# A change to a kernel

A Trainium2 kernel in Tile. Each change is traced through the code before it is run; then its result is given, and at the end why.

## The inputs

From the reference program:

~~~python
D_MODEL = 1024
BATCH = 1
SEQ = 1024
DEPTH = 2
PLE_DIM = 256
N_EVEN = (DEPTH + 1) // 2
N_ODD = DEPTH // 2
A_WIDTH = D_MODEL // 2
A_GROUPS = 4
A_GROUP_DIM = A_WIDTH // A_GROUPS
A_CHUNK = 128
B_HEADS = 4
B_HEAD_DIM = (D_MODEL // 2) // B_HEADS
B_WIDTH = B_HEADS * B_HEAD_DIM
B_CONV = 4
B_CHUNK = 64
C_HEADS = 8
C_HEAD_DIM = D_MODEL // (2 * C_HEADS)
C_VALUE_DIM = 2 * C_HEAD_DIM
Q_BLOCK = 128
D_FF = 4 * D_MODEL
EVEN_IN = 2 * A_WIDTH + 4 * B_WIDTH + 2 * B_HEADS
NORM_EPS = 1e-6
RES_SCALE = 0.5
kernel_name = 'hybrid_gmlp_gdn_diffattn_trunk'
_drawn_inputs = setup_inputs
def setup_inputs(seed: int = 0) -> dict:
    key = jax.random.key(seed)
    ks = jax.random.split(key, 32)
    f32 = jnp.float32
    def normal(k, shape, scale):
        return jax.random.normal(k, shape, f32) * scale
    def gain(k, shape):
        return 1.0 + 0.1 * jax.random.normal(k, shape, f32)
    dt = jnp.exp(jax.random.uniform(ks[9], (N_EVEN, B_HEADS), f32,
                                    minval=math.log(1e-3), maxval=math.log(1e-1)))
    return {
        'x': normal(ks[0], (BATCH, SEQ, D_MODEL), 1.0),
        'p': normal(ks[1], (DEPTH, BATCH, SEQ, PLE_DIM), 1.0),
        'ln_mix_e': gain(ks[2], (N_EVEN, D_MODEL)),
        'w_in_e': normal(ks[3], (N_EVEN, D_MODEL, EVEN_IN), D_MODEL ** -0.5),
        'gmlp_v_gain': gain(ks[4], (N_EVEN, A_WIDTH)),
        'gmlp_ws': normal(ks[5], (N_EVEN, A_GROUPS, A_CHUNK, A_CHUNK), A_CHUNK ** -0.5),
        'gmlp_bs': gain(ks[6], (N_EVEN, A_GROUPS, A_CHUNK)),
        'gdn_conv': normal(ks[7], (N_EVEN, B_CONV, 3 * B_WIDTH), B_CONV ** -0.5),
        'gdn_a_log': jnp.log(jax.random.uniform(ks[8], (N_EVEN, B_HEADS), f32, minval=1.0, maxval=16.0)),
        'gdn_dt_bias': dt + jnp.log(-jnp.expm1(-dt)),
        'gdn_out_gain': gain(ks[10], (N_EVEN, B_HEAD_DIM)),
        'w_out_e': normal(ks[11], (N_EVEN, A_WIDTH + B_WIDTH, D_MODEL), (A_WIDTH + B_WIDTH) ** -0.5 * RES_SCALE),
        'ln_mix_o': gain(ks[12], (N_ODD, D_MODEL)),
        'w_qkv_o': normal(ks[13], (N_ODD, D_MODEL, 3 * C_HEADS * C_VALUE_DIM), D_MODEL ** -0.5),
        'attn_q_gain': gain(ks[14], (N_ODD, C_HEAD_DIM)),
        'attn_k_gain': gain(ks[15], (N_ODD, C_HEAD_DIM)),
        'diff_lambda': normal(ks[16], (N_ODD, 4, C_HEAD_DIM), 0.1),
        'attn_sub_gain': gain(ks[17], (N_ODD, C_VALUE_DIM)),
        'w_out_o': normal(ks[18], (N_ODD, C_HEADS * C_VALUE_DIM, D_MODEL), (C_HEADS * C_VALUE_DIM) ** -0.5 * RES_SCALE),
        'ln_mlp': gain(ks[19], (DEPTH, D_MODEL)),
        'w_mlp1': normal(ks[20], (DEPTH, D_MODEL, D_FF), D_MODEL ** -0.5),
        'w_mlp2': normal(ks[21], (DEPTH, D_FF, D_MODEL), D_FF ** -0.5 * RES_SCALE),
        'ln_ple': gain(ks[22], (DEPTH, D_MODEL)),
        'w_ple_gate': normal(ks[23], (DEPTH, D_MODEL, D_MODEL), D_MODEL ** -0.5),
        'w_ple_proj': normal(ks[24], (DEPTH, PLE_DIM, D_MODEL), PLE_DIM ** -0.5 * RES_SCALE),
    }
def setup_inputs(seed=0):
    import zlib
    import numpy as np
    out = dict(_drawn_inputs(seed))
    spreads = {}
    factors = {'gmlp_v_gain': 3.496,
     'attn_q_gain': 3.067,
     'attn_k_gain': 3.262,
     'ln_ple': 5.002,
     'diff_lambda': 3.143}
    for name, (base, spread) in spreads.items():
        noise = np.random.default_rng([zlib.crc32(name.encode()), seed]).standard_normal(out[name].shape)
        drawn = base * np.exp(spread * noise) if base else spread * noise
        out[name] = __import__('jax').numpy.asarray(drawn.astype(out[name].dtype))
    for name, factor in factors.items():
        out[name] = (out[name] * factor).astype(out[name].dtype)
    return out
~~~

## The kernel

This version passes the check below. Parts that the changes do not touch are left out, as marked.

~~~python
import functools
import itertools
import math
from contextlib import ExitStack
import concourse.bass as bass
import concourse.tile as tile
from concourse import mybir
from concourse.masks import make_identity
F32 = mybir.dt.float32
F32R = mybir.dt.float32r
AF = mybir.ActivationFunctionType
ALU = mybir.AluOpType
AX = mybir.AxisListType
PSUM = bass.MemoryType.PSUM
DRAM = bass.MemoryType.DRAM
P = 128
D = 1024
S = 1024
KT = D // P
NT = S // P
HT = 512
EPS = 1e-6
TB = 4
RB = 8
AHEAD = 7
WB = 12
EARLY = 3000
LAG = 3
# ... lines 29 to 36 stand in the diff
    def __init__(self, tc):
        self.tc, self.engine = tc, tc.nc.tensor
        self.fill = False
        self.start(0)
    def start(self, lag):
        self.lag, self.last, self.before = lag, None, [None] * lag
        self.floor = None
    def slot(self):
        self.before.append(self.last)
    def behind(self, inst, mark):
        self.tc.add_manual_dep(inst.ins, mark, mybir.DependencyInfo(mybir.DependencyClass.NoSync, mybir.DependencyReason.DATA), reason="order of issue")
    def _next(self, inst):
# ... lines 49 to 53 left out
        if not self.fill:
# ... lines 55 to 57 left out
    def matmul(self, *a, **k):
        self._next(self.engine.matmul(*a, **k))
    def transpose(self, *a, **k):
        self._next(self.engine.transpose(*a, **k))
class Weight:
# ... lines 63 to 72 left out
    def load(self):
        ks = slice(len(self.raws) * self.per, min(self.nk, (len(self.raws) + 1) * self.per))
# ... lines 75 to 78 left out
    def at(self, k, cols=slice(None)):
        return [x[:, k % self.per, cols] for x in self.tiles[k // self.per]]
class Proj:
    def __init__(self, label, srcs, m, units, n, lo_engine=None):
        self.label, self.srcs, self.m, self.units, self.n, self.lo_engine = label, srcs, m, units, n, lo_engine
class Trunk:
    def __init__(self, tc, ctx):
        self.tc, self.nc = tc, tc.nc
        nc = self.nc
        self.cp = ctx.enter_context(tc.tile_pool(name="const", bufs=1))
        self.wp = ctx.enter_context(tc.tile_pool(name="w", bufs=2))
        self.hp = ctx.enter_context(tc.tile_pool(name="hs", bufs=1))
        self.tp = ctx.enter_context(tc.tile_pool(name="tmp", bufs=TB))
        self.sp = ctx.enter_context(tc.tile_pool(name="small", bufs=2))
        self.rp = ctx.enter_context(tc.tile_pool(name="region", bufs=1))
        self.ps = ctx.enter_context(tc.tile_pool(name="ps", bufs=2, space=PSUM))
        self.wide = ("mm",)
        self.dp = ctx.enter_context(tc.tile_pool(name="dram", bufs=1, space=DRAM))
        self.n = self.turn = 0
        self.pe = Ordered(tc)
        self.ident = self.cp.tile([P, P], F32, name="ident")
        make_identity(nc, self.ident)
        self.identr = self.cp.tile([P, P], F32R, name="identr")
        nc.vector.tensor_copy(self.identr, self.ident)
# ... lines 103 to 112 left out
    def tmp(self, cols=HT):
        t = self.tp.tile([P, HT], F32, tag="t", name=self.nm("t"))
        return t if cols == HT else t[:, :cols]
    def slot(self, tag, shape, dt=F32, name="s"):
        return self.rp.tile(shape, dt, tag=tag, name=self.nm(name))
    def aux(self, shape, tag, name):
        return self.ps.tile(shape, F32, tag=tag, name=self.nm(name))
    def mm_ps(self):
        self.turn += 1
        return self.aux([P, HT], self.wide[self.turn % len(self.wide)], "mm")
# ... lines 123 to 133 left out
    def stream(self, projs, first=None):
        def load(j):
            if j < len(projs):
                return Weight(self, projs[j].srcs, KT, projs[j].m, projs[j].lo_engine)
        nxt, later = first or load(0), []
        nxt.split()
        for j, cur in enumerate(projs):
            w, nxt = nxt, load(j + 1)
            for u, after in enumerate(cur.units(w)):
                for f in later:
                    f()
                later = [after] if after else []
                if nxt:
                    nxt.split(min(4, u * 4 // cur.n + 1))
                elif u >= cur.n - 1:
                    while later:
                        later.pop()()
                yield
    def mm3(self, ps, a, b, first, last, more=False):
        mm = functools.partial(self.pe.matmul, skip_group_check=more)
        mm(ps, lhsT=a[0], rhs=b[0], start=first, stop=False)
        mm(ps, lhsT=a[0], rhs=b[1], start=False, stop=False)
        mm(ps, lhsT=a[1], rhs=b[0], start=False, stop=last)
    def new_hs(self):
        self.hs_new = [[None] * KT, [None] * KT]
# ... lines 159 to 162 left out
    def split(self, src, hi, lo, lo_engine=None):
        self.nc.scalar.copy(hi, src)
        (lo_engine or self.nc.vector).tensor_tensor(lo, src, f32(hi), ALU.subtract)
        return hi, lo
    def put_h(self, k, half, h, gain):
        nc = self.nc
        hi, lo = self.hs_parts(half, k)
        nc.scalar.activation(hi, h, AF.Copy, scale=gain)
        nc.vector.scalar_tensor_tensor(lo, h, gain, f32(hi), ALU.mult, ALU.subtract)
        self.hs_new[half][k] = (hi, lo)
    def add_square(self, half, h):
# ... lines 174 to 177 left out
        else:
            sq = self.tmp()
# ... lines 180 to 184 left out
    def rms(self, half, sqs, ms=None, rows=True):
# ... lines 186 to 195 left out
        if rows:
            pb = self.aux_ps()
            for t in range(4):
                self.pe.matmul(pb[:, t * P : (t + 1) * P], lhsT=r[:, t : t + 1].to_broadcast([P, P]), rhs=self.ident, start=True, stop=True)
# ... lines 200 to 202 left out
    def mlp(self, x, x_tags, gain, w1, w2, gain_next, h_dram, p):
# ... lines 204 to 213 left out
        def operands():
            t3 = []
            for k in range(4):
                for m in (k, 4 + k):
                    self.normed(x[1][m], m, 1, gain)
                tt(x12[k], x22[k], x12[k], ALU.subtract)
                t3.append(self.split(x12[k], *self.hs_parts(1, k)))
            t2 = large(("A4", "A5"))
            for k in range(4):
                tt(x11[k], x12[k], x11[k], ALU.add)
                self.split(x11[k], *t2[k])
            t1s = []
            def make_t4():
                for k in range(4):
                    tt(x21[k], x21[k], x11[k], ALU.subtract)
                t4 = [self.split(x21[k], *t) for k, t in enumerate(large((x_tags[1][0], x_tags[0][0])))]
                t1s.extend(tt(self.tmp(), x22[k], x11[k], ALU.subtract) for k in range(4))
# ... lines 231 to 234 left out
            return t3, t2, make_t4, make_t1
# ... lines 236 to 239 left out
        def block(c, r, k):
            out = []
            for i in range(2):
                out.append(self.raw(2, 256))
                r0, c0 = (4 * k + 2 * i) * P, c * 512 + r * 256
                nc.sync.dma_start(out[i], w1[r0 : r0 + 2 * P, c0 : c0 + 256].rearrange("(k p) m -> p k m", p=P))
            return out
        def product(raws, b, ps=None):
# ... lines 248 to 336 left out
        t3, t2, make_t4, make_t1 = operands()
# ... lines 338 to 346 left out
        acc = [[accs[2 * h + m // 4][:, m % 4] for h in range(2)] for m in range(KT)]
# ... lines 348 to 381 left out
        def product2(n, ps=None, beside={}):
# ... lines 383 to 405 left out
        ps = product2(1, beside={8: (1, 0)})
# ... lines 407 to 409 left out
        ps = product2(6)
        for q in range(4):
            tt(u[q], u[q], ps[q], ALU.add)
        ps = product2(5, beside={4: (0, 4), 8: (0, 0), 12: (1, 4)})
# ... lines 414 to 422 left out
        ps = product2(7)
# ... lines 424 to 431 left out
        ps = product2(2)
# ... lines 433 to 461 left out
    def ple(self, pT, acc, wg, wpj, gain_next, h_dram):
        nc = self.nc
        gates = []
        def close():
# ... lines 466 to 472 left out
            t2 = self.tmp()
# ... lines 474 to 542 left out
    def load_x(self, rows, half, gain, h_dram):
# ... lines 544 to 546 left out
        def keep(k, ps):
            xt = self.slot(f"c{k % 4}", [P, HT], F32, "xt")
# ... lines 549 to 599 left out
    def attention(self, w_qkv, w_out, gain_next, h_dram):
# ... lines 601 to 615 left out
        def proj(label, srcs, t2s, evac):
            def units(w):
                for t2 in t2s:
                    ps = self.mm_ps()
                    for i in range(2):
                        h, c = tok(2 * t2 + i)
                        for k in range(KT):
                            self.mm3(ps[:, 256 * i : 256 * (i + 1)], [x[:, c] for x in hs[h][k]], w.at(k), k == 0, k == KT - 1)
                            if k == 3 or (k == 7 and i == 0):
                                yield None
                    yield evac(t2, ps)
            n = 256 // len(srcs)
            return Proj(label, [(ap, i * n) for i, ap in enumerate(srcs)], 256, units, 4 * len(t2s), nc.gpsimd)
        def proj_qk(hd, qk):
            def evac(t2, ps):
# ... lines 631 to 640 left out
                def scale():
# ... lines 642 to 692 left out
        class Block:
# ... lines 694 to 726 left out
            def transpose(me):
                me.aT = []
                for c in range((me.n + HT - 1) // HT):
                    k0, k1 = 4 * c, min(me.b + 1, 4 * c + 4)
                    pt = self.aux([P, HT], "tr", "tr")
                    for k in range(k0, k1):
                        self.pe.transpose(pt[:, (k - k0) * P : (k - k0 + 1) * P], me.lg[0][:, k * P : (k + 1) * P], self.ident)
                    me.aT.append(self.slot(next(aT_tag), [P, HT], F32, "aT"))
                    nc.scalar.copy(me.aT[c][:, : (k1 - k0) * P], pt[:, : (k1 - k0) * P])
            def value(me):
# ... lines 737 to 749 left out
                bs = slice(4 * hf, 4 * hf + 4)
                c0 = self.sp.tile([P, 4], F32, tag="c0", name=self.nm("c0"))
# ... lines 752 to 789 left out
        fill = self.stream(projs)
# ... lines 791 to 847 left out
    def mix_part(self, h, n, w_out, h_dram):
        nc = self.nc
        cols = slice(h * HT, (h + 1) * HT)
        for m in range(KT):
            if m % 2 == 0:
                w = self.weight(w_out[0 : n * P, m * P : (m + 2) * P], n, 256)
            res = self.tmp()
            nc.sync.dma_start(res, h_dram[m, :, cols])
            ps = self.mm_ps()
            for k in range(n):
                self.mm3(ps, w.at(k, slice((m % 2) * P, (m % 2 + 1) * P)), self.mixed[h][k], k == 0, k == n - 1)
# ... lines 859 to 861 left out
            nc.sync.dma_start(h_dram[m, :, cols], res)
    def mix_out(self, h, acc, w_out, h_dram, gain_next, k0=0):
        nc = self.nc
        cols = slice(h * HT, (h + 1) * HT)
        n = KT - k0
        wide = 256 if n == KT else 512
        for m in range(KT):
            ml = m % (wide // P)
            if ml == 0:
                w = self.weight(w_out[k0 * P :, m * P : m * P + wide], n, wide, per=512 // wide)
            a = acc(m)
            nc.sync.dma_start(a, h_dram[m, :, cols])
            ps = self.mm_ps()
            for k in range(n):
                if h == 1 and k0 and (m, k) == (6, 0):
                    self.pe.floor = self.rb_mark
                self.mm3(ps, w.at(k, slice(ml * P, (ml + 1) * P)), self.mixed[h][k0 + k], k == 0, k == n - 1)
                self.pe.floor = None
                if k < n - 1:
                    yield
            nc.vector.tensor_tensor(a, a, ps, ALU.add)
            self.add_square(h, a)
            nc.sync.dma_start(h_dram[m, :, cols], a)
            yield
        self.sqs_last = self.sqs[h]
        if h == 0:
            self.rb[0] = self.rms(0, self.sqs[0])[1]
            self.rb_mark = self.pe.mark
            lows = []
            for m in range(KT):
                a = acc(m)
                inst = nc.vector.scalar_tensor_tensor(a, a, gain_next[:, m : m + 1], self.rb[0], ALU.mult, ALU.mult)
                if m > 1:
                    self.pe.behind(inst, lows[m - 2])
                hi, lo = self.hs_new[0][m] = self.hs_parts(0, m)
                nc.scalar.copy(hi, a)
                lows.append(nc.vector.tensor_tensor(lo, a, f32(hi), ALU.subtract).ins.name)
        yield
# ... lines 900 to 902 left out
    def even_mix(self, first, rows_of_rest, rest_of_x, w_in, ws, bs, conv, a_log, dt_bias, v_gain, o_gain, masks, w_out, gain_next, h_dram):
        nc = self.nc
        NC = NT
        G = 4
        HD = 128
# ... lines 908 to 911 left out
        def carve(shape, i=1):
# ... lines 913 to 915 left out
            assert used[i] <= 512
# ... lines 917 to 924 left out
        self.mixed = [[None] * KT, [None] * KT]
        def rt(t):
            return r[t // 4][:, t % 4 : t % 4 + 1]
        aux = self.aux
        def flat(ap):
            return ap.rearrange("p a b -> p (a b)")
# ... lines 931 to 934 left out
        z_dram = self.dp.tile([NC, P, 512], F32, name="z_dram")
        small = {n: carve([P, NC, G]) for n in ("hb", "beta", "g", "nbe")}
        ba = carve([P, NC, 8])
        eg = carve([P, 3, NC, G])
        ec, dec, etot = eg[:, 0], eg[:, 1], eg[:, 2]
# ... lines 940 to 944 left out
        og = carve([P, HD])
        wT = self.slot("c9", [P, G, P], F32, "wT")
        tails = carve([P, 12, 3])
        state = self.slot("c7", [P, G, HD], F32, "state")
        nc.vector.memset(state, 0.0)
        def gates():
            nc.scalar.activation(nea, nea, AF.Exp)
            nc.scalar.activation(hb, ba[:, :, 0:4], AF.Tanh, scale=0.5)
            nc.vector.tensor_scalar(beta, hb, 0.5, 0.5, ALU.mult, ALU.add)
            nc.vector.tensor_scalar(hb, beta, 0.5, None, ALU.mult)
            y, e = small["nbe"], g
# ... lines 956 to 962 left out
            for i, ms in enumerate(((U,), (V,), (U, V))):
                for m in ms:
                    self.pe.matmul(pg[:, i], lhsT=m, rhs=flat(g), start=m is ms[0], stop=m is ms[-1])
            nc.scalar.activation(eg.rearrange("p a c h -> p a (c h)"), pg, AF.Exp)
            nc.vector.tensor_copy(flat(gsum), pg[:, 0])
            self.split(flat(gsum), flat(gparts[:, 0]), flat(gparts[:, 1]))
            nc.vector.tensor_scalar(flat(nsum), pg[:, 0], -1.0, None, ALU.mult)
        def spatial_weights():
            wsr = self.tmp().rearrange("p (g t) -> p g t", g=G)
            nc.sync.dma_start(wsr, ws.rearrange("g t s -> t g s"))
            pt = aux([P, G, P], "aux", "pws")
            for i in range(G):
                self.pe.transpose(pt[:, i], wsr[:, i], self.ident)
            nc.vector.tensor_tensor(wT, pt, bc(U, G, 1), ALU.mult)
        qkv_lo, z_lo, uv_lo = nc.vector, nc.vector, nc.vector
        qkv, made = {}, set()
        def proj_qkv(i, j, hfs):
            def units(w):
                for hf in hfs:
                    if (i, hf) not in qkv:
                        qkv[i, hf] = self.slot(f"A{i + 3 * hf}", [P, G, HT], F32, "qkv")
                    first = (i, hf, j) == (1, 0, 0)
                    pss = [self.mm_ps() for _ in range(2)] if first else []
                    for k, ml in itertools.product(range(KT), range(2)) if first else ():
                        self.mm3(pss[ml], w.at(k, slice(ml * P, (ml + 1) * P)), hs_first[k], k == 0, k == KT - 1)
                        if k < KT - 1:
                            yield None
                    for ml in range(2):
                        m = i * 4 + j * 2 + ml
                        ps = pss[ml] if first else self.mm_ps()
                        for k in range(0 if first else KT):
                            self.mm3(ps, w.at(k, slice(ml * P, (ml + 1) * P)), hs[hf][k], k == 0, k == KT - 1)
                            if k < KT - 1:
                                yield None
                        cx = self.slot(f"c{10 + m % 2}", [P, 3 + HT], F32, "cx")
                        if hf:
                            nc.vector.tensor_copy(cx[:, 0:3], tails[:, m])
                        else:
                            nc.vector.memset(cx[:, 0:3], 0.0)
                        nc.vector.tensor_tensor(cx[:, 3:], ps, rb[hf], ALU.mult)
                        if not hf:
                            nc.vector.tensor_copy(tails[:, m], cx[:, HT : HT + 3])
                        y = self.tmp()
                        nc.scalar.activation(y, cx[:, 3:], AF.Copy, scale=conv[:, 3, m : m + 1])
                        for tap in range(3):
                            nc.vector.scalar_tensor_tensor(y, cx[:, tap : tap + HT], conv[:, tap, m : m + 1], y, ALU.mult, ALU.add)
                        th = self.tmp()
                        nc.scalar.activation(th, y, AF.Tanh, scale=0.5)
                        nc.vector.scalar_tensor_tensor(qkv[i, hf][:, m % 4], th, 1.0, y, ALU.add, ALU.mult)
                        made.add((i, hf, m % 4))
                        yield None
            c0 = 1024 + i * 512 + j * 256
            return Proj("qkv", [(w_in[:, c0 : c0 + 256], 0)], 256, units, 16 * len(hfs), qkv_lo)
        def proj_tok(label, w, t2, done):
            wide = w.m > 256
            ps = [] if wide else [self.mm_ps()]
            for i in range(2):
                t = 2 * t2 + i
                c = slice((t % 4) * P, (t % 4 + 1) * P)
                if wide:
                    ps.append(self.mm_ps())
                o = ps[i][:, 0:264] if wide else ps[0][:, 256 * i : 256 * (i + 1)]
                for k in range(KT):
                    self.mm3(o, [x[:, c] for x in hs[t // 4][k]], w.at(k), k == 0, k == KT - 1)
                    if k % 2 and (k < 7 or i == 0):
                        yield None
            yield done(ps if wide else [ps[0][:, 0:256], ps[0][:, 256:512]])
        def proj_z(j):
            def units(w):
                for t2 in range(4):
                    def done(ps):
                        z = self.tmp() if j else self.slot(f"c{2 + t2 % 2}", [P, HT], F32, "z")
                        for i in range(2):
                            if j == 0:
                                nc.vector.tensor_scalar(ba[:, 2 * t2 + i], ps[i][:, 256:264], rt(2 * t2 + i), None, ALU.mult)
                            nc.scalar.activation(z[:, i * 256 : (i + 1) * 256], ps[i][:, 0:256], AF.Copy, scale=rt(2 * t2 + i))
                        th = self.tmp() if j else self.slot(f"c{4 + t2 % 2}", [P, HT], F32, "z")
                        nc.scalar.activation(th, z, AF.Tanh, scale=0.5)
                        nc.vector.scalar_tensor_tensor(z, th, 1.0, z, ALU.add, ALU.mult)
# ... lines 1042 to 1076 stand in the diff
                    t = 2 * t2 + i
                    x = gv[:, t].rearrange("p (g d) -> p g d", d=HD)
                    nc.vector.tensor_reduce(mean[:, i], x, AX.X, ALU.add)
                    nc.vector.tensor_scalar(mean[:, i], mean[:, i], 1.0 / HD, None, ALU.mult)
                    nc.gpsimd.tensor_tensor(x, x, bc(mean[:, i], HD), ALU.subtract)
                    sq = self.tmp()
                    nc.scalar.activation(sq, gv[:, t], AF.Square)
                    nc.vector.tensor_reduce(var[:, i], sq.rearrange("p (g d) -> p g d", d=HD), AX.X, ALU.add)
                nc.vector.tensor_scalar(var, var, 1.0 / HD, EPS, ALU.mult, ALU.add)
                rv = self.sp.tile([P, 8], F32, tag="lrv", name=self.nm("rv"))
                nc.gpsimd.tensor_tensor(rv, flat(var), self.mhalf[:, 0:8], ALU.pow)
                for i in range(2):
# ... lines 1089 to 1112 stand in the diff
            nc.scalar.copy(hi, flat(pt))
            nc.vector.tensor_tensor(lo, flat(pt), f32(hi), ALU.subtract)
            self.mixed[hf][k] = (hi, lo)
        def put_b(hf):
            assert len(closed) >= 4 * (hf + 1)
            for i in range(G):
                pt = self.mm_ps().rearrange("p (t i) -> p t i", i=P)
                for t in range(4):
                    self.pe.transpose(pt[:, t], qkv[0, hf][:, i, t * P : (t + 1) * P], self.ident)
                put_ab(hf, 4 + i, pt)
                yield
        spill = self.dp.tile([NC, 3, P, G * P], F32, name="spill")
        diag = self.dp.tile([NC, G, 4, 32, 32], F32, name="diag")
        solved = self.dp.tile([P, 1024], F32, name="solved")
        nbe = small["nbe"]
        def part(i, c):
            hf = c // 4
            assert all((i, hf, m) in made for m in range(G))
            return qkv[i, hf][:, :, slice((c % 4) * P, (c % 4 + 1) * P)]
# ... lines 1132 to 1139 left out
        def keep(c, i, t):
            nc.sync.dma_start(spill[c, i], flat(t))
        def fetch(c, i, t):
            nc.sync.dma_start(flat(t), spill[c, i])
            return t
        def ahead(c):
# ... lines 1146 to 1150 left out
            for own, other in ((gsum, 1), (nsum, -1)):
                e = self.slot(("c6", "d0")[c % 2] if other > 0 else f"c{2 + c % 2}", [P, G, P], F32, "dec")
                for h in range(G):
                    nc.scalar.activation(e[:, h], pd[:, h], AF.Exp, scale=-float(other), bias=own[:, c, h : h + 1])
                nc.gpsimd.affine_select(e, e, pattern=[[0, G], [-other, P]], base=0, channel_multiplier=other, compare_op=ALU.is_gt if other > 0 else ALU.is_ge, fill=0.0)
                out.append(e)
            am, du = out
            keep(c, 1, du)
            k = part(1, c)
            pt = aux([P, G, P], "tr", "pk")
            for h in range(G):
                self.pe.transpose(pt[:, h], k[:, h], self.ident)
            rk = inverse_length(pt, "rk", self.slot(f"c{4 + c % 2}", [P, G, HD], F32, "sq"))
            kt = self.slot(f"c{c % 2}", [P, G, HD], F32, "kt")
            for h in range(G):
# ... lines 1166 to 1174 stand in the diff
            for h in range(G):
                self.pe.matmul(pp[:, h], lhsT=k[:, h], rhs=k[:, h], start=True, stop=True)
            for h in range(G):
                nc.vector.scalar_tensor_tensor(am[:, h], pp[:, h], sc[:, h : h + 1], am[:, h], ALU.mult, ALU.mult)
            for b in range(4):
                z = slice(32 * b, 32 * b + 32)
                nc.sync.dma_start(diag[c, :, b].rearrange("h i j -> i h j"), am[z, :, z])
            keep(c, 0, am)
            yield
# ... lines 1184 to 1198 stand in the diff
        mid, ch = {}, {}
        def prep(c):
            k, v = part(1, c), part(2, c)
            kt = fetch(c, 2, self.slot(f"c{c % 2}", [P, G, HD], F32, "kt"))
            du = fetch(c, 1, self.slot(f"c{2 + c % 2}", [P, G, P], F32, "dec"))
            pt = aux([P, G, P], "tr", "pv")
            for h in range(G):
                self.pe.transpose(pt[:, h], v[:, h], self.ident)
            vb = v
            for h in range(G):
                nc.scalar.activation(vb[:, h], pt[:, h], AF.Copy, scale=hb[:, c, h : h + 1])
# ... lines 1210 to 1212 left out
            for h in range(G):
                self.pe.transpose(pt[:, h], q[:, h], self.ident)
            rq = inverse_length(pt, "rq", self.slot(("d0", "c6")[c % 2], [P, G, HD], F32, "sq"))
# ... lines 1216 to 1221 left out
            mid[c] = [k, kt, vb, nbe[:, c], q, qk, rq]
            yield
        def inverse(c):
# ... lines 1225 to 1228 left out
            x64 = inv[0:64, 2:4].rearrange("p a h t -> p (a h t)").rearrange("p (h t) -> p h t", h=G)
            nc.gpsimd.memset(x64[0:32, :, 32:64], 0.0)
            for b in range(4):
                z = slice(32 * b, 32 * b + 32)
                nc.sync.dma_start(xs[z], src[b])
                if b < 2:
                    nc.sync.dma_start(x64[z, :, z], src[b])
            xst = inv[:, 1]
            nc.vector.transpose(flat(xst), flat(xs))
            xt = self.slot(f"c{4 + c % 2}", [P, G, P], F32, "xt")
            nc.gpsimd.memset(xt, 0.0)
            for b in range(4):
                z = slice(32 * b, 32 * b + 32)
                nc.vector.tensor_copy(xt[z, :, z], xst[z])
            yield
            py = aux([P, G, 32], "tr", "py")
            for h in range(G):
                for b in (0, 2):
                    z0, z1 = slice(32 * b, 32 * b + 32), slice(32 * b + 32, 32 * b + 64)
                    self.pe.matmul(py[z0, h], lhsT=am[z1, h, z0], rhs=xst[z1, h], start=True, stop=True)
            yt = inv[:, 4]
            for b in (0, 2):
                nc.scalar.copy(yt[32 * b : 32 * b + 32], py[32 * b : 32 * b + 32])
            yield
            pz = aux([P, 2, G, 32], "tr", "pz")
            for h in range(G):
                for b in (0, 2):
                    z0 = slice(32 * b, 32 * b + 32)
                    self.pe.matmul(pz[z0, 0, h], lhsT=xs[z0, h], rhs=yt[z0, h], start=True, stop=True)
# ... lines 1258 to 1265 stand in the diff
                self.pe.matmul(py[:, h], lhsT=am[64:P, h, 0:64], rhs=xt[64:P, h, 64:P], start=True, stop=True)
            yt = inv[0:64, 6:8].rearrange("p a h t -> p (a h t)").rearrange("p (h t) -> p h t", h=G)
            nc.scalar.copy(yt, py)
            yield
# ... lines 1270 to 1276 stand in the diff
            xt = ch.pop(c)
            k, kt, vb, nbe, q, qk, rq = mid.pop(c)
            pk = aux([P, G, HD], "sc", "pks")
            for h in range(G):
                self.pe.matmul(pk[:, h], lhsT=k[:, h], rhs=st[:, h], start=True, stop=True)
            for h in range(G):
                nc.vector.scalar_tensor_tensor(vb[:, h], pk[:, h], nbe[:, h : h + 1], vb[:, h], ALU.mult, ALU.add)
            po = aux([P, G, HD], "sc", "po1")
# ... lines 1285 to 1287 left out
            nc.vector.tensor_tensor(o, po, bc(ec[:, c], HD), ALU.mult)
            yield
            pv = aux([P, G, HD], "sc", "pvn")
            for h in range(G):
                self.pe.matmul(pv[:, h], lhsT=xt[:, h], rhs=vb[:, h], start=True, stop=True)
# ... lines 1293 to 1295 left out
            if c < NC - 1:
                pu = aux([P, G, HD], "sc", "pst")
                for h in range(G):
                    self.pe.matmul(pu[:, h], lhsT=kt[:, h], rhs=vn[:, h], start=True, stop=True)
                st2 = self.slot(f"c{7 + (c + 1) % 2}", [P, G, HD], F32, "state")
# ... lines 1301 to 1303 left out
            po = aux([P, G, HD], "sc", "po2")
# ... lines 1305 to 1309 left out
        def emit_out(c, o, vn, rq):
            sq = vn
            nc.scalar.activation(sq, o, AF.Square)
            so = self.sp.tile([P, G], F32, tag="so", name=self.nm("so"))
            nc.vector.tensor_reduce(so, sq, AX.X, ALU.add)
            nc.vector.tensor_tensor(so, so, rq, ALU.mult)
            nc.vector.tensor_tensor(so, so, rq, ALU.mult)
            nc.vector.tensor_scalar(so, so, 1.0 / (HD * HD), EPS, ALU.mult, ALU.add)
            fo = self.sp.tile([P, G], F32, tag="fo", name=self.nm("fo"))
            nc.gpsimd.tensor_tensor(fo, so, self.mhalf[:, 0:G], ALU.pow)
# ... lines 1320 to 1341 stand in the diff
        def pump(n):
            nonlocal done
            self.pe.fill = True
            while done < n:
                next(fill, None)
                done += 1
                if done % 5 == 0:
                    next(rest_of_x, None)
            self.pe.fill = False
        pump(2)
        self.wide = ("mm", "sc")
# ... lines 1353 to 1355 left out
        for t, ap in ((dtb, dt_bias), (nea, a_log), (og, o_gain)):
            nc.scalar.dma_start(t, ap.partition_broadcast(P))
# ... lines 1358 to 1364 left out
        def run(g, slot=True):
# ... lines 1366 to 1369 left out
        def out():
            with self.tc.high_priority(EARLY):
                while outs:
                    emit_out(*outs.pop(0))
# ... lines 1374 to 1376 left out
        def chunk(st, inv, front, n, parts=SLOTS):
            gens = dict(s=st, i=inv, p=front)
            for what, units in zip(parts, share(n, len(parts))):
# ... lines 1380 to 1382 left out
                pump(done + units)
# ... lines 1384 to 1387 left out
        for i, n in enumerate(share(FILLA, NC + 1)):
# ... lines 1389 to 1393 left out
            pump(done + n)
        for n in share(FILLB, 10):
            run(solver, False)
            self.pe.slot()
            pump(done + n)
        run(solver, False)
        self.wide = ("mm",)
        invs = [inverse(c) for c in range(NC)] + [none]
        run(invs[0], False)
        f0 = prep(0)
        chunk(none, invs[0], f0, FILLC, ("ip", "i", "i", "i", ""))
        chunk(none, none, f0, 0, ("p", "p"))
# ... lines 1406 to 1412 stand in the diff
        for _ in fill:
            pass
        for _ in put_b(1):
            pass
def trunk(tc, x, p, ln_mix_e, w_in_e, gmlp_v_gain, gmlp_ws, gmlp_bs, gdn_conv, gdn_a_log, gdn_dt_bias, gdn_out_gain,
          w_out_e, ln_mix_o, w_qkv_o, attn_q_gain, attn_k_gain, diff_lambda, attn_sub_gain, w_out_o, ln_mlp, w_mlp1,
          w_mlp2, ln_ple, w_ple_gate, w_ple_proj, masks, out):
    with ExitStack() as ctx:
        T = Trunk(tc, ctx)
        nc = tc.nc
        h_dram = T.dp.tile([KT, P, S], F32, name="h_dram")
        xs = x[0].rearrange("(h u t p) f -> h u p t f", h=2, u=2, p=P)
        def rows(half):
            tiles = [T.slot(("A1", "A2", "A4", "A5")[2 * half + u], [P, 2, D], F32, "x") for u in range(2)]
            for c in range(2):
                for u in range(2):
                    nc.sync.dma_start(tiles[u][:, :, c * HT : (c + 1) * HT], xs[half, u, :, :, c * HT : (c + 1) * HT])
                if half == 0:
                    first.load()
            return [tiles[t // 2][:, t % 2] for t in range(4)]
        cols = T.cp.tile([P, P], F32, name="cols")
        vr = T.tmp()
        nc.scalar.dma_start(vr[0:8, 0:P], ln_mix_e[0].rearrange("(k p) -> k p", p=P))
        first = Weight(T, [(w_in_e[0][:, 1536:1792], 0)], KT, 256)
        x0 = rows(0)
        pt = T.aux_ps()
        T.pe.transpose(pt[:, 0:8], vr[0:8, 0:P], T.ident[0:8, 0:8])
# ... lines 1440 to 1444 left out
        for _ in T.load_x(x0, 0, gain[0], h_dram):
            pass
        x1 = []
        def rows_of_rest():
            x1.extend(rows(1))
            vr = T.tmp()
# ... lines 1451 to 1457 left out
            T.pe.transpose(pt[:, 0:P], vr[:, 0:P], T.ident)
            nc.vector.tensor_copy(cols[:, 8:], pt[:, 8:P])
        rest = T.load_x(x1, 1, gain[0], h_dram)
        T.even_mix(first, rows_of_rest, rest, w_in_e[0], gmlp_ws[0], cols[:, 96:100], conv, gdn_a_log[0], gdn_dt_bias[0], gmlp_v_gain[0], gdn_out_gain[0], masks, w_out_e[0], gain[1], h_dram)
        T.attn_consts(attn_q_gain[0], attn_k_gain[0], diff_lambda[0], attn_sub_gain[0], lam_init)
        for layer in range(2):
            T.wide = ("mm", "tr")
            accs = [None] * 4
            def acc_of(m, h):
                i = 2 * h + m // 4
                if accs[i] is None:
                    accs[i] = T.slot(f"A{i}", [P, 4, HT], F32, "acc")
                return accs[i][:, m % 4]
            if layer:
                T.new_hs()
                for _ in T.mix_out(0, lambda m: acc_of(m, 0), w_out_o[0], h_dram, gain[4], KA[0]):
                    pass
            for _ in T.mix_out(1, lambda m: acc_of(m, 1), (w_out_e, w_out_o)[layer][0], h_dram, gain[3 * layer + 1], KA[1] * layer):
                pass
            x = [[acc_of(m, 0) for m in range(KT)] if layer else T.x0, [acc_of(m, 1) for m in range(KT)]]
            T.wide = ("mm", "tr", "aux", "sc")
            acc, pT = T.mlp(x, (("A0", "A1") if layer else ("A1", "A0"), ("A2", "A3")), gain[3 * layer + 1], w_mlp1[layer], w_mlp2[layer], gain[3 * layer + 2], h_dram, p[layer, 0])
            T.wide = ("mm", "tr")
            if layer:
                T.ple_out(pT, acc, w_ple_gate[1], w_ple_proj[1], out[0])
                break
            T.ple(pT, acc, w_ple_gate[0], w_ple_proj[0], gain[3], h_dram)
            T.wide = ("mm",)
            T.attention(w_qkv_o[0], w_out_o[0], gain[4], h_dram)
# ... lines 1487 to 1498 left out
def kernel(**inputs):
# ... lines 1500 to 1502 left out
    from concourse import mybir as _mybir
    from concourse.bass_utils import run_bass_kernel_spmd as _run
# ... lines 1505 to 1517 left out
~~~

## The check

Each version is built for the chip and then run in the instruction-level simulator with its race detector on. The run must end, and the outputs must be finite and agree with the reference within bounds. A version can fail by a data race, a semaphore race, a deadlock, NaN or inf, wrong values, a read of memory that it has not written, or a refusal by the build. The simulator fills memory that was never written with NaN and refuses most reads of bytes that still belong to an earlier tile. Tile gives a tile its slot at its first write; tiles of one tag take their slots in the order in which the code first writes them, while other ready work may be reordered; a deadlock over slots is found when the kernel is built. The race detector takes semaphore waits and drains, with what follows from them, as order. Queue order serves between TensorE's matmuls and transposes, except in the row-tile case below; on another engine it does not order a compute instruction's write after an earlier compute instruction's read, whatever the distance. It also counts as data races, when nothing orders them, two engines on one PSUM bank and 32-partition quadrant, reads included; two matmuls from different row tiles of one tiling mode into one bank and quadrant; and two Pool instructions in which different Q7 cores both read or both write the same 16 partitions, the cores being counted from each operand's start partition. A wait on an engine's compute instruction covers its earlier compute instructions. Most reads of SBUF or PSUM bytes last written under another tensor's name are refused, padding included.

## Change 1, to the kernel above

~~~diff
--- before.py
+++ after.py
@@ -29,8 +29,8 @@
 KA = (6, 5)
 MARKS = ((64, 50), (192, 144), (223, 168))
 TAIL = 220
-FILLA, FILLB, FILLC = 48, 30, 34
-FILLS = (16, 16, 16, 7, 28, 28, 28, 28)
+FILLA, FILLB, FILLC = 48, 48, 32
+FILLS = (32, 32, 32, 32, 28, 28, 28, 28)
 def f32(ap):
     return ap.bitcast(F32)
 class Ordered:
@@ -1042,35 +1042,33 @@
                         nc.gpsimd.tensor_tensor(z.rearrange("p (a d) -> p a d", d=HD), z.rearrange("p (a d) -> p a d", d=HD), bc(og, 4, 1), ALU.mult)
                         nc.sync.dma_start(z_dram[2 * t2 : 2 * t2 + 2, :, j * 256 : (j + 1) * 256].rearrange("t p f -> p t f"), z.rearrange("p (t f) -> p t f", t=2))
                     yield from proj_tok("z", w, t2, done)
+                made.add(f"z{j}")
             srcs = [(w_in[:, 2560 + j * 256 : 2816 + j * 256], 0)] + ([(w_in[:, 3072:3080], 256)] if j == 0 else [])
             return Proj("z", srcs, 264 if j == 0 else 256, units, 32, z_lo)
-        def proj_uv(hf):
-            g = {}
-            def tile_(col, j):
-                def units(w):
-                    if j == 0:
-                        g[col] = self.slot((("A1", "A2"), ("A2", "A0"))[col > 0][hf], [P, 4, 512], F32, "guv")
-                    for t2 in range(2):
-                        def done(ps):
-                            for i in range(2):
-                                nc.scalar.activation(g[col][:, 2 * t2 + i, j * 256 : (j + 1) * 256], ps[i], AF.Gelu_apprx_tanh, scale=rt(4 * hf + 2 * t2 + i))
-                            if j == 1:
-                                if col:
-                                    norm_v(t2)
-                                else:
-                                    gate(t2)
-                        yield from proj_tok(f"uv{hf}", w, 2 * hf + t2, done)
-                    if j == 1 and col == 0:
-                        yield from put_a()
-                        if hf == 0:
-                            yield from put_b(0)
-                c0 = col + j * 256
-                return Proj(f"uv{hf}", [(w_in[:, c0 : c0 + 256], 0)], 256, units, 16, uv_lo)
-            def norm_v(t2):
-                gv = g[512]
-                if t2 == 0:
-                    g["vg"] = self.slot("c10", [P, 512], F32, "vg")
-                    nc.sync.dma_start(g["vg"], v_gain.partition_broadcast(P))
+        uv_dram = self.dp.tile([2, NT, P, 512], F32, name="uv_dram")
+        def proj_uv(col, j, start=None):
+            def units(w):
+                if start:
+                    start()
+                for t2 in range(4):
+                    def done(ps):
+                        t = self.tmp()
+                        for i in range(2):
+                            nc.scalar.activation(t[:, 256 * i : 256 * (i + 1)], ps[i], AF.Gelu_apprx_tanh, scale=rt(2 * t2 + i))
+                        nc.sync.dma_start(uv_dram[col, 2 * t2 : 2 * t2 + 2, :, j * 256 : (j + 1) * 256].rearrange("t p f -> p t f"), t.rearrange("p (t f) -> p t f", t=2))
+                    yield from proj_tok("uv", w, t2, done)
+            c0 = col * 512 + j * 256
+            return Proj("uv", [(w_in[:, c0 : c0 + 256], 0)], 256, units, 32, uv_lo)
+        guv = {}
+        def norm_v(hf):
+            assert len(closed) >= 4
+            gu, gv = guv[hf] = [self.slot(t, [P, 4, 512], F32, "guv") for t in (("A1", "A2"), ("A2", "A0"))[hf]]
+            vg = self.slot("c10", [P, 512], F32, "vg")
+            nc.sync.dma_start(vg, v_gain.partition_broadcast(P))
+            for t2 in range(2):
+                ts = slice(2 * t2, 2 * t2 + 2)
+                for col, g in ((1, gv), (0, gu)):
+                    nc.sync.dma_start(g[:, ts], uv_dram[col, 4 * hf + 2 * t2 : 4 * hf + 2 * t2 + 2].rearrange("t p f -> p t f"))
                 mean = self.sp.tile([P, 2, G], F32, tag="lmean", name=self.nm("mean"))
                 var = self.sp.tile([P, 2, G], F32, tag="lvar", name=self.nm("var"))
                 for i in range(2):
@@ -1089,24 +1087,23 @@
                     t = 2 * t2 + i
                     x = gv[:, t].rearrange("p (g d) -> p g d", d=HD)
                     nc.vector.tensor_tensor(x, x, bc(rv[:, 4 * i : 4 * i + 4], HD), ALU.mult)
-                    nc.gpsimd.tensor_tensor(gv[:, t], gv[:, t], g["vg"], ALU.mult)
-            def gate(t2):
-                gv, gu = g[512], g[0]
-                for t in (2 * t2, 2 * t2 + 1):
-                    ps = self.mm_ps().rearrange("p (g d) -> p g d", d=HD)
-                    for i in range(G):
-                        self.pe.matmul(ps[:, i], lhsT=wT[:, i], rhs=gv[:, t, i * HD : (i + 1) * HD], start=True, stop=True)
-                    for i in range(G):
-                        a = gu[:, t, i * HD : (i + 1) * HD]
-                        nc.vector.scalar_tensor_tensor(a, ps[:, i], bs[:, i : i + 1], a, ALU.add, ALU.mult)
-            def put_a():
+                    nc.gpsimd.tensor_tensor(gv[:, t], gv[:, t], vg, ALU.mult)
+        def gate(hf):
+            gu, gv = guv[hf]
+            for t in range(4):
+                ps = self.mm_ps().rearrange("p (g d) -> p g d", d=HD)
                 for i in range(G):
-                    pt = self.mm_ps().rearrange("p (t i) -> p t i", i=P)
-                    for t in range(4):
-                        self.pe.transpose(pt[:, t], g[0][:, t, i * HD : (i + 1) * HD], self.ident)
-                    put_ab(hf, i, pt)
-                    yield
-            return [tile_(col, j) for col in (512, 0) for j in range(2)]
+                    self.pe.matmul(ps[:, i], lhsT=wT[:, i], rhs=gv[:, t, i * HD : (i + 1) * HD], start=True, stop=True)
+                for i in range(G):
+                    a = gu[:, t, i * HD : (i + 1) * HD]
+                    nc.vector.scalar_tensor_tensor(a, ps[:, i], bs[:, i : i + 1], a, ALU.add, ALU.mult)
+                yield
+            for i in range(G):
+                pt = self.mm_ps().rearrange("p (t i) -> p t i", i=P)
+                for t in range(4):
+                    self.pe.transpose(pt[:, t], gu[:, t, i * HD : (i + 1) * HD], self.ident)
+                put_ab(hf, i, pt)
+                yield
         def put_ab(hf, k, pt):
             hi = self.hp.tile([P, HT], F32R, tag=f"hi{hf}{k}", name=self.nm("ahi"))
             lo = self.hp.tile([P, HT], F32R, tag=f"lo{hf}{k}", name=self.nm("alo"))
@@ -1166,9 +1163,9 @@
                 nc.scalar.activation(kt[:, h], pt[:, h], AF.Copy, scale=dec[:, c, h : h + 1])
             keep(c, 2, kt)
             sc = self.sp.tile([P, G], F32, tag="sc", name=self.nm("sc"), bufs=3)
-            nc.vector.tensor_tensor(sc, rk, rk, ALU.mult)
+            nc.vector.scalar_tensor_tensor(sc, rk, -1.0, rk, ALU.mult, ALU.mult)
             nc.vector.tensor_tensor(sc, sc, beta[:, c], ALU.mult)
-            nc.vector.scalar_tensor_tensor(nbe[:, c], sc, -1.0, ec[:, c], ALU.mult, ALU.mult)
+            nc.vector.tensor_tensor(nbe[:, c], sc, ec[:, c], ALU.mult)
             nc.vector.tensor_tensor(hb[:, c], hb[:, c], rk, ALU.mult)
             yield
             pp = aux([P, G, P], "aux", "pkk")
@@ -1184,15 +1181,15 @@
         def solve():
             work = self.slot("A3", [P, 2, 32, 32], F32, "work")
             a, x = work[:, 0], work[:, 1]
-            nc.sync.dma_start(flat(a), diag.rearrange("c h b i j -> (c h b) (i j)"))
-            nc.scalar.activation(flat(x), flat(a), AF.Copy, scale=-1.0)
+            for y in (x, a):
+                nc.sync.dma_start(flat(y), diag.rearrange("c h b i j -> (c h b) (i j)"))
             nc.vector.memset(flat(x)[:, 0 : 1024 : 33], 1.0)
             t = self.slot("B", [P, 256], F32, "outer")
             for j in range(1, 31):
                 n = 31 - j
                 o = t[:, 0 : n * j].rearrange("p (i n) -> p i n", n=j)
                 nc.vector.tensor_tensor(o, a[:, j + 1 :, j : j + 1].to_broadcast([P, n, j]), x[:, j : j + 1, 0:j].to_broadcast([P, n, j]), ALU.mult)
-                nc.vector.tensor_tensor(x[:, j + 1 :, 0:j], x[:, j + 1 :, 0:j], o, ALU.subtract)
+                nc.vector.tensor_tensor(x[:, j + 1 :, 0:j], x[:, j + 1 :, 0:j], o, ALU.add)
                 if j % 3 == 0:
                     yield
             nc.sync.dma_start(solved, flat(x))
@@ -1258,8 +1255,8 @@
                 self.pe.matmul(pz[32:64, 1, h], lhsT=yt[0:32, h], rhs=xs[0:32, h], start=True, stop=True)
             for b in (0, 2):
                 z0, z1 = slice(32 * b, 32 * b + 32), slice(32 * b + 32, 32 * b + 64)
-                nc.vector.tensor_scalar(xt[z0, :, z1], pz[z0, 0], -1.0, None, ALU.mult)
-            nc.vector.tensor_scalar(x64[32:64, :, 0:32], pz[32:64, 1], -1.0, None, ALU.mult)
+                nc.vector.tensor_copy(xt[z0, :, z1], pz[z0, 0])
+            nc.vector.tensor_copy(x64[32:64, :, 0:32], pz[32:64, 1])
             yield
             py = aux([64, G, 64], "tr", "py")
             for h in range(G):
@@ -1270,7 +1267,7 @@
             pz = aux([64, G, 64], "tr", "pz")
             for h in range(G):
                 self.pe.matmul(pz[:, h], lhsT=x64[:, h], rhs=yt[:, h], start=True, stop=True)
-            nc.vector.tensor_scalar(xt[0:64, :, 64:P], pz, -1.0, None, ALU.mult)
+            nc.vector.tensor_copy(xt[0:64, :, 64:P], pz)
             ch[c] = xt
             yield
         def step(c, st):
@@ -1320,22 +1317,32 @@
             nc.vector.scalar_tensor_tensor(fo, fo, HD ** -0.5, rq, ALU.mult, ALU.mult)
             for h in range(G):
                 nc.scalar.activation(o[:, h], o[:, h], AF.Copy, scale=fo[:, h : h + 1])
+            assert "z1" in made
             nc.sync.dma_start(vn, z_dram[c].rearrange("p (h d) -> p h d", d=HD))
             nc.gpsimd.tensor_tensor(o, o, vn, ALU.mult)
             closed.append(c)
-        def mix_first():
+        def mixing():
             t = []
             def acc(m):
                 if m % 4 == 0 and len(t) == m // 4:
                     t.append(self.slot(("A1", "A0")[m // 4], [P, 4, HT], F32, "acc"))
                 return t[m // 4][:, m % 4]
+            yield from gate(0)
+            yield from put_b(0)
+            norm_v(1)
             self.new_hs()
-            yield from self.mix_out(0, acc, w_out, h_dram, gain_next)
+            mix = self.mix_out(0, acc, w_out, h_dram, gain_next)
+            yield from itertools.islice(mix, 4 * KT)
+            yield from gate(1)
+            yield from mix
             self.x0 = [acc(m) for m in range(KT)]
         states = [state]
-        uv0, uv1 = proj_uv(0), proj_uv(1)
-        fill = itertools.chain(self.stream([proj_qkv(1, 0, (0,)), proj_qkv(2, 0, (0,)), proj_qkv(1, 1, (0, 1)), proj_z(0), proj_qkv(1, 0, (1,)), proj_qkv(2, 1, (0, 1)),
-                            proj_z(1), proj_qkv(0, 0, (0,)), proj_qkv(0, 1, (0, 1)), proj_qkv(0, 0, (1,)), proj_qkv(2, 0, (1,)), *uv0, *uv1], first), mix_first())
+        fill = itertools.chain(self.stream([
+            proj_qkv(1, 0, (0,)), proj_qkv(2, 0, (0,)), proj_qkv(1, 1, (0, 1)), proj_z(0),
+            proj_qkv(1, 0, (1,)), proj_qkv(2, 1, (0, 1)),
+            proj_uv(1, 0), proj_qkv(0, 0, (0,)), proj_qkv(0, 1, (0, 1)),
+            proj_z(1), proj_qkv(0, 0, (1,)), proj_qkv(2, 0, (1,)), proj_uv(1, 1), proj_uv(0, 0),
+            proj_uv(0, 1, lambda: norm_v(0))], first), mixing())
         closed = []
         outs = []
         done = 0
@@ -1406,7 +1413,8 @@
         for c in range(NC):
             run(invs[c + 1], False)
             chunk(step(c, states[c]), invs[c + 1], prep(c + 1) if c + 1 < NC else none, FILLS[c])
-            out()
+            if "z1" in made:
+                out()
         self.pe.start(0)
         while outs:
             emit_out(*outs.pop(0))
~~~

### Trace

1. The hunks in the diff's order.
- Constants: FILLB 30 to 48, FILLC 34 to 32, FILLS begins 32, 32, 32, 32.
- `proj_z` adds `made.add(f"z{j}")`.
- `proj_uv(col, j, start)` sends GELU results through `self.tmp()` to a new DRAM tile `uv_dram` [2, 8, 128, 512]. `norm_v(hf)` loads them into tags A1/A2 (hf 0) or A2/A0 (hf 1), with `vg` in c10.
- `gate(hf)` merges the old gate and `put_a`: PSUM tag mm, `hi{hf}{k}` and `lo{hf}{k}`.
- `ahead`: `sc` becomes negative and `nbe` loses its -1.
- `solve`: two loads of `diag` into tag A3, and subtract becomes add.
- `inverse`: three negations become `tensor_copy`.
- `emit_out` asserts `"z1" in made`. `mixing` replaces `mix_first`. The fill list is reordered.
- `out()` becomes conditional.

2. Signs. `scalar_tensor_tensor(sc, rk, -1.0, rk, mult, mult)` gives -rk², and times beta it is the negative of the old `sc`. Then `nbe = sc * ec` equals the old `-sc * ec`. `am` is `pp * sc * am`, so both `spill[c, 0]` and `diag` hold -A. In `solve`, old x = -A and `x -= A[:, j] x[j]`. New x = a = -A and `x += a[:, j] x[j]`. At j=1, n=30, and at j=30, n=1: the same values. The signs agree in this part.

3. Blocks in `inverse`. `py` takes `lhsT=am`, now negated, and `pz` is linear in `yt`, so a plain copy of `pz` equals the old -1 times `pz`. This holds for the 32-blocks, for `x64[32:64, :, 0:32]` and for the 64-block. VectorE reads one PSUM input and writes fp32 to SBUF, on the partitions the old instruction used, so the operands are legal.

4. Unit counts. A `proj_qkv` half yields 2*8 = 16, except the first, with 7+2 = 9. `proj_tok` yields 4+3+1 = 8 per t2, so z or uv yields 32. The new ends are: 9, 25, 57, z0 89, qkv(1,0,(1)) 105, qkv(2,1) 137, uv(1,0) 169, qkv(0,0,(0)) 185, qkv(0,1) 217, z1 249, qkv(0,0,(1)) 265, qkv(2,0,(1)) 281, uv(1,1) 313, uv(0,0) 345, uv(0,1) 377.
The value of `done` before the FILLA loop depends on left-out lines. The old constants fit 89: 89+48+30+34 = 201, exactly where the old qkv(0,0,(0)) and the hf 0 part of qkv(0,1) end, and 201+48 = 249 is where old qkv(2,0,(1)) ends, before `prep(4)`.

5. With 89 the new counts are 137, then 185, then 217. Does `work` in A3 collide with `qkv[0, 1]`? That tile is first written after unit 201, and the solver's runs end by 185. `work` is first written and last read before it. No cycle there.

6. `out()` at c=0: `done` reaches 249, the last z1 yield, and `made.add("z1")` runs only at the next resume. So `emit_out(0)` waits until chunk 1's end. Does the delay lock a slot, such as that of `rq`, against `prep(2)`? `emit_out(0)` needs step 0 and z1, whose matmuls all stand before chunk 1, and it issues no TensorE work. Ready work may be reordered, so it can release its tiles. The allocations of `rq` and `vn` are left out, so that is as far as the lines go. For `z_dram`, both column halves are written in code before `emit_out` reads them.

7. `prep(4)` in chunk 3 needs `(0, 1, m)` and `(2, 1, m)`. `done` is 313 by then against 281, so they are made.

8. `norm_v(0)`: its assertion wants `len(closed) >= 4`. `done` is 345 after chunk 3, chunks 0 to 3 are closed once its `out()` has run, and unit 346 falls in chunk 4. A1 and A2 held `qkv[1, 0]` and `qkv[2, 0]`, used by steps 0 to 3, which have been emitted. The slots are free.

9. `uv_dram`: who writes each byte before its first read? The writer is in `done`: `nc.sync.dma_start(uv_dram[col, 2 * t2 : 2 * t2 + 2, :, j * 256 : (j + 1) * 256]...)`. Each `proj_uv(col, j)` therefore fills only 256 of 512 columns of its plane.
- uv(1,0), units 138-169: plane 1, columns 0:256.
- uv(1,1), units 282-313: plane 1, columns 256:512.
- uv(0,0), units 314-345: plane 0, columns 0:256.
- uv(0,1), units 346-377: plane 0, columns 256:512.

The reader is `for col, g in ((1, gv), (0, gu)): nc.sync.dma_start(g[:, ts], uv_dram[col, 4 * hf + 2 * t2 : ...]...)`, with all 512 columns.

10. When does the reader run? The list has `proj_uv(0, 1, lambda: norm_v(0))`, and `units` begins `if start: start()` before `for t2 in range(4)`. The first resume, unit 346, emits `norm_v(0)` whole. At t2=0 its second load reads `uv_dram[0, 0:2, :, 0:512]`, and at t2=1 `uv_dram[0, 2:4, :, 0:512]`. Columns 256:512 of plane 0 have had no write in code: uv(0,1) writes `[0, 0:2, :, 256:512]` only at its eighth yield, `[0, 2:4]` at its sixteenth.

11. Could a dependency turn the order round? Tile follows code order for one tile's accesses, so the later store is a write after that read and is held behind it. No other line printed writes `uv_dram`, and `g[:, ts]` is not reloaded. Half of `gu(0)` therefore comes from DRAM never written, on every schedule. `gate(0)` multiplies by it: `scalar_tensor_tensor(a, ps[:, i], bs..., a, ALU.add, ALU.mult)` for i = 2, 3, then `put_ab(0, 2)` and `put_ab(0, 3)`. The old code had `gu` written by the activations themselves and gated only in the j == 1 `done`.

12. Plane 1 in the same call is complete at 313. `norm_v(1)` comes from `mixing`, after 377, when all four quarters exist.

13. `mixing`: `islice(mix, 4 * KT)` is 32 yields at 8 per m, so m=0..3. `gate(1)` then reads `gv(1)` in A0, and only afterwards does `acc(4)` take A0. A1 for `acc(0)` follows the last transposes of `gu(0)`. `gate(1)` takes no `tmp` and no square-sum tile, so a held square sum does not block it. By `done` = 457 the mix is inside m=7, and `rms` comes in the final drain.

14. Weighing. Signs, slot order and unit counts hold as far as printed. The fault in steps 9 to 11 is certain and independent of schedule: the first load of `gu` takes plane 0, columns 256:512, before any store to them. The forecast is a read of memory never written. If the fill value were only noticed later, it would appear as NaN in the gating, but the read comes first.

Verdict before the run: it reads memory that it has not written, or goes out of bounds (chance of passing: 4 in 100).

### Result

The version produced NaN or inf.

~~~text
NonfiniteError: uv_dram_234 has 65536 nan elements, 50%
~~~

## Trying a fix

Steps 9 to 11 found it. The 65536 nan elements, 50%, are columns 256:512 of `uv_dram[0, 0:2]`: half of 2 * 128 * 512 elements. The load of `gu` has to follow `proj_uv(0, 1)`; moving only it into `gate` keeps `norm_v(0)` early.

~~~diff
--- before.py
+++ after.py
@@ -1063,11 +1063,10 @@
         def norm_v(hf):
             assert len(closed) >= 4
-            gu, gv = guv[hf] = [self.slot(t, [P, 4, 512], F32, "guv") for t in (("A1", "A2"), ("A2", "A0"))[hf]]
+            gv = guv[hf] = self.slot(("A2", "A0")[hf], [P, 4, 512], F32, "guv")
             vg = self.slot("c10", [P, 512], F32, "vg")
             nc.sync.dma_start(vg, v_gain.partition_broadcast(P))
             for t2 in range(2):
                 ts = slice(2 * t2, 2 * t2 + 2)
-                for col, g in ((1, gv), (0, gu)):
-                    nc.sync.dma_start(g[:, ts], uv_dram[col, 4 * hf + 2 * t2 : 4 * hf + 2 * t2 + 2].rearrange("t p f -> p t f"))
+                nc.sync.dma_start(gv[:, ts], uv_dram[1, 4 * hf + 2 * t2 : 4 * hf + 2 * t2 + 2].rearrange("t p f -> p t f"))
                 mean = self.sp.tile([P, 2, G], F32, tag="lmean", name=self.nm("mean"))
                 var = self.sp.tile([P, 2, G], F32, tag="lvar", name=self.nm("var"))
@@ -1090,5 +1089,7 @@
                     nc.gpsimd.tensor_tensor(gv[:, t], gv[:, t], vg, ALU.mult)
         def gate(hf):
-            gu, gv = guv[hf]
+            gv = guv[hf]
+            gu = self.slot(("A1", "A2")[hf], [P, 4, 512], F32, "guv")
+            nc.sync.dma_start(gu, uv_dram[0, 4 * hf : 4 * hf + 4].rearrange("t p f -> p t f"))
             for t in range(4):
                 ps = self.mm_ps().rearrange("p (g d) -> p g d", d=HD)
~~~

`gate(0)` first runs after unit 377, when all of plane 0 has been stored, and plane 1 is complete at 313 before `norm_v(0)`. Tags, sizes and yields stay. In A1 `gu(0)` still precedes `acc(0)`; in A2 `gu(1)` follows the matmuls of `gate(0)` that read `gv(0)`, and A0 is unchanged. No new slot cycle appears in the printed lines. The remaining risk is a later fault that the stopped run never reached, in the gating, the delayed outputs or the mix. Chance of passing: 85 in 100.

The patched version passed the check.

The pass confirms that `gu` loaded in `gate` finds plane 0 written; the patched version was not run on a chip. The unit numbers 377 and 313 given with the patch should be 384 and 320, as recounted below; the order that they were used for is the same. The patch cures the fault: the load now follows the stores that it reads, and no check is touched. It gives up issuing the `gu` loads early: in `norm_v(0)` under `proj_uv(0, 1)`, and in `norm_v(1)` before the first four m of the mix. `norm_v(0)` keeps its place.

## Why change 1 failed

The order of emission in the code decides the case: Tile takes dependencies in program order, so a load that stands before a store to the same bytes is not made to wait for it; the store waits for the load. Before the change, activations wrote `g[col]` directly and `gate(t2)` followed in the `j == 1` `done`, after both column halves.

A chip would be harmed too: by the code, half of `gu` is whatever DRAM held, and `gate(0)` multiplies by it.

The trace in hindsight. The trace's cause was right, but the result is classed as NaN, where the verdict expected the class of never-written reads. Steps 9 to 11 decided it and hold, apart from the unit numbers in steps 9 and 10.

Step 14 is right about the fault but wrong about how it shows: it kept NaN for a later notice, "in the gating". The message names `uv_dram_234` itself, so the NaN was reported at the DRAM source of the load.

Step 4 miscounts the first `proj_qkv` half. Its loop runs over `itertools.product(range(KT), range(2))` and yields for both `ml` at each `k < KT - 1`, so it gives 14 + 2 = 16 units, not 7 + 2 = 9. Every end in step 4 and every unit number from it in steps 5 to 13 is therefore 7 too low: z0 ends at 96, z1 at 256, uv(1,1) at 320, uv(0,0) at 352 and uv(0,1) at 384. The old constants then fit a start of 96, since 96+48+30+34 = 208, where the hf 0 part of the old qkv(0,1) ends. With that start the pump counts move by 7 as well, and 464 is inside m=7, so the order of events in steps 5 to 13 stays the same. Step 14 is wrong to say that the unit counts hold. The count of 8 yields per `t2` is right.

The start, 96 as much as 89, is inferred around left-out lines, and step 6 rested on unseen allocations. The pass of the patched version, which keeps both, supports the order of events in the simulator without testing the start itself.

To carry over. When a producer is split into column pieces that go through DRAM, list which piece is emitted last and check that every full-width load stands after it in code, above all a load hooked to the start of that last piece.
